# A change to a kernel

A Trainium2 kernel in raw Bass for eight cores. Each change is traced through the code before it is run; then its result is given, and at the end why.

## The inputs

From the reference program:

~~~python
D_MODEL = 1024
BATCH = 1
SEQ = 1024
DEPTH = 1
N_MIXERS = 2
N_CONV_LAYERS = (DEPTH + N_MIXERS - 1) // N_MIXERS
N_ATTN_LAYERS = DEPTH // N_MIXERS
CONV_KERNEL = 31
CONV_EXPAND = 2
HEAD_DIM = 128
HEADS_PER_GROUP = D_MODEL // HEAD_DIM
DILATED_GROUPS = ((128, 1), (512, 4), (2048, 16))
N_GROUPS = len(DILATED_GROUPS)
N_TOTAL_HEADS = N_GROUPS * HEADS_PER_GROUP
GROUP_WIDTH = HEADS_PER_GROUP * HEAD_DIM
QKV_WIDTH = N_GROUPS * 3 * GROUP_WIDTH
BLOCK = 128
ALIBI_MAX = 8.0
D_FF = 2816
FFN_KERNEL = 3
EPS = 1e-6
kernel_name = "hybrid_conformer_dilated_attn_convffn"
_drawn_inputs = setup_inputs
def setup_inputs(seed: int = 0) -> dict:
    key = jax.random.key(seed)
    ks = jax.random.split(key, 24)
    f32 = jnp.float32
    nrm = lambda k, shape, scale: jax.random.normal(k, shape, f32) * scale
    D, Lc, La = D_MODEL, N_CONV_LAYERS, N_ATTN_LAYERS
    return {
        "x": jax.random.normal(ks[0], (BATCH, SEQ, D), f32),
        "norm_mix": 1.0 + nrm(ks[1], (DEPTH, D), 0.02),
        "norm_ffn": 1.0 + nrm(ks[2], (DEPTH, D), 0.02),
        "cm_w_in": nrm(ks[3], (Lc, D, CONV_EXPAND * D), D ** -0.5),
        "cm_b_in": nrm(ks[4], (Lc, CONV_EXPAND * D), 0.02),
        "cm_dw": nrm(ks[5], (Lc, CONV_KERNEL, D), CONV_KERNEL ** -0.5),
        "cm_dw_b": nrm(ks[6], (Lc, D), 0.02),
        "cm_ln_g": 1.0 + nrm(ks[7], (Lc, D), 0.02),
        "cm_ln_b": nrm(ks[8], (Lc, D), 0.02),
        "cm_w_out": nrm(ks[9], (Lc, D, D), D ** -0.5),
        "cm_b_out": nrm(ks[10], (Lc, D), 0.02),
        "at_w_qkv": nrm(ks[11], (La, D, QKV_WIDTH), D ** -0.5),
        "at_q_norm": 1.0 + nrm(ks[12], (La, N_TOTAL_HEADS, HEAD_DIM), 0.02),
        "at_k_norm": 1.0 + nrm(ks[13], (La, N_TOTAL_HEADS, HEAD_DIM), 0.02),
        "at_w_out": nrm(ks[14], (La, GROUP_WIDTH, D), GROUP_WIDTH ** -0.5),
        "ff_w_up": nrm(ks[15], (DEPTH, D, 2 * D_FF), D ** -0.5),
        "ff_dw": nrm(ks[16], (DEPTH, FFN_KERNEL, 2 * D_FF), FFN_KERNEL ** -0.5),
        "ff_dw_b": nrm(ks[17], (DEPTH, 2 * D_FF), 0.02),
        "ff_w_down": nrm(ks[18], (DEPTH, D_FF, D), D_FF ** -0.5),
    }
def setup_inputs(seed=0):
    import zlib
    import numpy as np
    out = dict(_drawn_inputs(seed))
    spreads = {}
    factors = {'norm_mix': 4.163,
     'norm_ffn': 4.129,
     'cm_b_in': 4.276,
     'cm_ln_g': 4.179,
     'cm_ln_b': 5.058,
     'cm_b_out': 3.004,
     'ff_dw_b': 4.381,
     'cm_dw_b': 5.21}
    for name, (base, spread) in spreads.items():
        noise = np.random.default_rng([zlib.crc32(name.encode()), seed]).standard_normal(out[name].shape)
        drawn = base * np.exp(spread * noise) if base else spread * noise
        out[name] = __import__('jax').numpy.asarray(drawn.astype(out[name].dtype))
    for name, factor in factors.items():
        out[name] = (out[name] * factor).astype(out[name].dtype)
    return out
~~~

## The kernel

This version passes the check below.

~~~python
from contextlib import ExitStack
import concourse.bass as bass
from concourse import mybir
F32 = mybir.dt.float32
F32R = mybir.dt.float32r
ALU = mybir.AluOpType
ACT = mybir.ActivationFunctionType
P = 128
EPS = 1e-6
CORES = 8
PE_TILE = 6
def column_layout(KT, TAPS, NP, FFK):
    at, n = {}, 0
    for name, size in (("norm_mix", KT), ("norm_ffn", KT), ("b_in", 2 * KT), ("dw_b", KT), ("ln_g", KT), ("ln_b", KT),
                       ("b_out", KT), ("halo_mask", FFK - 1), ("dw", KT * TAPS), ("ff_dw", 2 * NP * FFK),
                       ("ff_dw_b", 2 * NP)):
        at[name] = n
        n += size
    return at, n
def conformer_ffn_core(nc, x, cols_in, w_in, w_out, w_up, w_down, out, TAPS, FFK):
    T, D = out.shape
    KT = D // P
    NP = w_up.shape[0]
    W = x.shape[2]
    TC = T + FFK - 1
    PAD = TAPS - 1
    HALO = W - T
    assert HALO == PAD + FFK - 1 and T == P and KT == 8 and w_in.shape[0] == KT
    at, NCOLS = column_layout(KT, TAPS, NP, FFK)
    EARLY = at["dw"] + TAPS
    FIRST_TAPS = (18, 19, 18, 19, 18, 19, 23, 20)
    PE_TAPS = FIRST_TAPS[PE_TILE]
    DVE_TILES = tuple(c for c in range(KT) if c != PE_TILE)
    POOL_SUMS = [0]
    for taps in FIRST_TAPS:
        POOL_SUMS.append(POOL_SUMS[-1] + TAPS - taps - 1)
    PRODUCTS_BEFORE = (0, 6, 19, 31, 44, 56, 69, 77)
    SQUARES_AFTER = (83, 89)
    GLU_AT = {0: {16: 1}, 1: {15: 2}, 2: {13: 3}, 3: {11: 4}, 4: {8: 5}, 5: {6: 6}}
    JOIN_AT, JOIN_POOL_AT = 1, 5
    RING = 6
    RMS1_AFTER = 6
    WARM_UPS, KEEP_WARM = 8, 8
    FIRST_GATE_AFTER = 5
    RESIDUALS_FIRST = 4
    SQUARES_FOLDED = {3: (1, 2, 3), 4: (4,), 5: (5,), 6: (6,)}
    SHIFT_TILES, SHIFT_AFTER = (0, 1, 2), 5
    SHIFT_PRODUCT = 66
    SHIFTED_LATE, SHIFT_AT = 5, (5, 11)
    STATS = (0, 1, 2, 3, 4, 5, 6, 7)
    BIG, SMALL = 8, 8
    CH = 1
    LAG = 2
    WD = LAG + 1
    NCH = KT // CH
    SUMMED, FOLDS = 2, 4
    HALVES = (slice(0, KT // 2), slice(KT // 2, KT))
    B_GATE, B_A, B_STAT, B_PECONV = 0, 2, 7, 0
    B_IDLE = 5
    B_CONV = (4, 5)
    B_MEAN, B_VAR, B_RMS2 = 6, 7, 4
    B_OUT = (0, 1, 2, 3, 4, 5, 4, 5)
    B_DOWN = 6
    UP_BANKS = 6
    ctx = ExitStack()
    with ctx:
        def sb(name, shape, dt=F32):
            return ctx.enter_context(nc.sbuf_tensor(name, shape, dt))
        def sem(name):
            return ctx.enter_context(nc.semaphore(name))
        xT = sb("xT", [P, KT, W])
        sq = sb("sq", [P, KT, W])
        xg = sb("xg", [P, KT, W])
        first_tile = sb("first_tile", [P, 2, W])
        hT = sb("hT", [P, KT, W])
        uT = sb("uT", [P, KT, W])
        vT = sb("vT", [P, KT, TC])
        zT = sb("zT", [P, KT, TC])
        x2T = sb("x2T", [P, KT, TC])
        std = sb("std", [P, W])
        rstd = sb("rstd", [P, W])
        sig = sb("sig", [P, 2, W])
        prods = sb("prods", [P, RING, TC])
        pool_acc = sb("pool_acc", [P, 2, TC])
        pool_sum = sb("pool_sum", [P, 2, TC])
        pe_part = sb("pe_part", [P, TC])
        neg_shift = sb("neg_shift", [P, TC])
        off_sq = sb("off_sq", [P, TC])
        var = sb("var", [P, TC])
        cols = sb("cols", [P, NCOLS])
        ones = sb("ones", [P, P])
        ident = sb("ident", [P, P])
        eps = sb("eps", [P, 1])
        unread = sb("unread", [P, 1])
        diag = sb("diag", [P, PE_TAPS, P])
        big = sb("big", [P, BIG, 2, KT, P])
        small = sb("small", [P, SMALL, D])
        wd_hi = sb("wd_hi", [P, WD, D], F32R)
        wd_lo = sb("wd_lo", [P, WD, D], F32R)
        y_g = sb("y_g", [P, 2, T])
        y_v = sb("y_v", [P, 2, T])
        silu_g = sb("silu_g", [P, 2, T])
        act = sb("act", [P, 2, T])
        act_hi = sb("act_hi", [P, LAG + 1, T], F32R)
        act_lo = sb("act_lo", [P, LAG + 1, T], F32R)
        out_sb = sb("out_sb", [P, D])
        ps = ctx.enter_context(nc.psum_tensor("ps", [P, 8, 512], F32))
        def col(name, n=0):
            o = at[name] + n
            return cols[:, o:o + 1]
        def tap_col(c, j):
            return col("dw", (0 if c == PE_TILE else c + (c < PE_TILE)) * TAPS + j)
        x_loaded = [sem(f"x_loaded{n}") for n in range(2)]
        cols_loaded, taps_loaded, stored = sem("cols_loaded"), sem("taps_loaded"), sem("stored")
        gate0_loaded = [sem(f"gate0_loaded{n}") for n in range(2)]
        big_loaded = [sem(f"big_loaded{n}") for n in range(BIG)]
        small_loaded = [sem(f"small_loaded{n}") for n in range(SMALL)]
        ones_ready, ident_zero, ident_ready, diag_ready = (
            sem("ones_ready"), sem("ident_zero"), sem("ident_ready"), sem("diag_ready"))
        x_folded, rms1_summed, std1_ready, rstd1_ready, h1_ready = (
            sem("x_folded"), sem("rms1_summed"), sem("std1_ready"), sem("rstd1_ready"), sem("h1_ready"))
        xg_ready, first_scaled = sem("xg_ready"), sem("first_scaled")
        gate_done, a_done, sig_raw, sig_ready, glu_ready = (
            sem("gate_done"), sem("a_done"), sem("sig_raw"), sem("sig_ready"), sem("glu_ready"))
        dve_tap = [sem("dve_tap_even"), sem("dve_tap_odd")]
        dve_conv, dve_joined, product_ready, pool_tap, pe_conv, pe_conv_out = (
            sem("dve_conv"), sem("dve_joined"), sem("product_ready"), sem("pool_tap"), sem("pe_conv"),
            sem("pe_conv_out"))
        shift_summed, shift_ready, shifted, part_shifted, v_squared, off_ready, squares_ready = (
            sem("shift_summed"), sem("shift_ready"), sem("shifted"), sem("part_shifted"), sem("v_squared"),
            sem("off_ready"), sem("squares_ready"))
        off_squared, centred, var_ready, std_ready, rstd_ready, scaled, z_ready = (
            sem("off_squared"), sem("centred"), sem("var_ready"), sem("std_ready"),
            sem("rstd_ready"), sem("scaled"), sem("z_ready"))
        out_done, x2_ready, x2_squared, x2_folded, rms2_summed, std2_ready, rstd2_raw, rstd2_ready, h2_ready = (
            sem("out_done"), sem("x2_ready"), sem("x2_squared"), sem("x2_folded"), sem("rms2_summed"),
            sem("std2_ready"), sem("rstd2_raw"), sem("rstd2_ready"), sem("h2_ready"))
        x2g_ready, first_up_ready = sem("x2g_ready"), sem("first_up_ready")
        up_g, up_v, g_first, v_first, g_second, v_second, g_taps, v_taps = (
            sem("up_g"), sem("up_v"), sem("g_first"), sem("v_first"), sem("g_second"), sem("v_second"),
            sem("g_taps"), sem("v_taps"))
        silu_ready, act_ready, act_hi_ready, act_lo_ready, wd_hi_ready, wd_lo_ready, down_done = (
            sem("silu_ready"), sem("act_ready"), sem("act_hi_ready"), sem("act_lo_ready"), sem("wd_hi_ready"),
            sem("wd_lo_ready"), sem("down_done"))
        summed = [sem(f"summed{n}") for n in range(2)]
        out_ready = [sem(f"out_ready{n}") for n in range(2)]
        def conv_slot(n, e):
            return ps[:, B_CONV[n % 2], e * 256:e * 256 + TC]
        shifted_ready, squared = {PE_TILE: (pe_conv_out, 1)}, {}
        for n, c in enumerate(DVE_TILES):
            shifted_ready[c] = (shifted, 1) if c < SHIFTED_LATE else (dve_conv, n + 1)
        for c in range(KT):
            squared[c] = max(c - SHIFTED_LATE + 2, 1)
        def up_tile(p, half):
            return first_tile[:, half, 0:TC] if p == 0 else ps[:, (2 * p + half) % UP_BANKS, 0:TC]
        block = ctx.enter_context(nc.Block())
        @block.sync
        def _(sp):
            def load_big(n, src):
                sp.dma_start(big[:, n % BIG].rearrange("p g k c -> p (g k c)"), src).then_inc(big_loaded[n % BIG], 16)
            def load_small(n, src):
                sp.dma_start(small[:, n % SMALL], src).then_inc(small_loaded[n % SMALL], 16)
            for n, k in enumerate(HALVES):
                sp.dma_start(xT[:, k, :], x[:, k, :]).then_inc(x_loaded[n], 16)
                sp.dma_start(big[:, 0, 0, k].rearrange("p k c -> p (k c)"),
                             w_in[0][:, n * D // 2:(n + 1) * D // 2]).then_inc(gate0_loaded[n], 16)
            sp.dma_start(big[:, 0, 1].rearrange("p k c -> p (k c)"), w_in[0][:, D:]).then_inc(big_loaded[0], 16)
            for c in range(1, KT):
                load_big(c, w_in[c])
                if c == 1:
                    sp.dma_start(cols[:, EARLY:], cols_in[:, EARLY:]).then_inc(taps_loaded, 16)
            for m in range(KT):
                load_small(m, w_out[m])
            for p in range(BIG):
                sp.wait_ge(a_done, p + 1)
                load_big(KT + p, w_up[p])
            for p in range(NP):
                if p < SMALL:
                    sp.wait_ge(out_done, p + 1)
                else:
                    sp.wait_ge(wd_lo_ready, p - SMALL + 1)
                load_small(KT + p, w_down[p])
                if p + BIG < NP:
                    sp.wait_ge(up_v, p + 1)
                    load_big(KT + BIG + p, w_up[p + BIG])
            sp.wait_ge(out_ready[0], 1)
            sp.dma_start(out[:, 0:D // 2], out_sb[:, 0:D // 2]).then_inc(stored, 16)
            sp.wait_ge(stored, 2 * 16)
        @block.gpsimd
        def _(pool):
            g = nc.gpsimd
            g.memset(ones[:, :], 1.0 / D).then_inc(ones_ready, 1)
            g.memset(eps[:, :], EPS).then_inc(ones_ready, 1)
            g.memset(ident[:, :], 0.0).then_inc(ident_zero, 1)
            pool.wait_ge(ident_zero, 1)
            g.affine_select(out=ident[:, :], in_=ident[:, :], compare_op=ALU.not_equal, fill=1.0, base=0,
                            pattern=[[-1, P]], channel_multiplier=1).then_inc(ident_ready, 1)
            pool.wait_ge(ident_ready, 1)
            pool.wait_ge(cols_loaded, 16)
            o = at["dw"]
            g.tensor_tensor(diag[:, :, :], ident[:, :].unsqueeze(1).broadcast_to([P, PE_TAPS, P]),
                            cols[:, o:o + PE_TAPS].unsqueeze(2).broadcast_to([P, PE_TAPS, P]),
                            ALU.mult).then_inc(diag_ready, 1)
            number = 0
            for c in range(KT):
                count = TAPS - FIRST_TAPS[c]
                for i in range(2, count + 1):
                    pool.wait_ge(product_ready, number + min(i + 1, count))
                    summed_so_far = POOL_SUMS[c] + (i - 2 if i == count else max(i - 3, 0))
                    if summed_so_far:
                        pool.wait_ge(pool_tap, summed_so_far)
                    acc = pool_acc[:, i % 2, :]
                    if i < count:
                        before = prods[:, (number + i - 2) % RING, :] if i < 4 else acc
                        ins = g.tensor_tensor(acc, before, prods[:, (number + i) % RING, :], ALU.add)
                    else:
                        n = DVE_TILES.index(c) if c != PE_TILE else 0
                        if n >= 2:
                            pool.wait_ge(dve_conv, n - 1)
                        dst = pe_part[:, :] if c == PE_TILE else pool_sum[:, n % 2, :]
                        ins = g.tensor_tensor(dst, pool_acc[:, 0, :], pool_acc[:, 1, :], ALU.add)
                    ins.then_inc(pool_tap, 1)
                number += count
                if c == PE_TILE:
                    pool.wait_ge(shift_ready, 1)
                    pool.wait_ge(pool_tap, POOL_SUMS[c + 1])
                    g.tensor_tensor(pe_part[:, :], pe_part[:, :], neg_shift[:, :], ALU.add).then_inc(part_shifted, 1)
            for p in range(NP):
                pool.wait_ge(wd_hi_ready, p + 1)
                g.tensor_tensor(wd_lo[:, p % WD, :], small[:, p % SMALL, :], wd_hi[:, p % WD, :].bitcast(F32),
                                ALU.subtract).then_inc(wd_lo_ready, 1)
        @block.scalar
        def _(a):
            s = nc.scalar
            a.dma_start(cols[:, 0:EARLY], cols_in[:, 0:EARLY]).then_inc(cols_loaded, 16)
            a.wait_ge(ones_ready, 2)
            def load_table(func):
                s.activation(unread[:, :], eps[:, :], func)
            load_table(ACT.Sqrt)
            a.wait_ge(x_loaded[0], 16)
            a.wait_ge(cols_loaded, 16)
            for k in range(KT):
                if k == KT // 2:
                    a.wait_ge(x_loaded[1], 16)
                s.activation(xg[:, k, :], xT[:, k, :], ACT.Copy, scale=col("norm_mix", k)).then_inc(xg_ready, 1)
            a.wait_ge(rms1_summed, 1)
            s.activation(std[:, :], ps[:, B_STAT, 0:W], ACT.Sqrt, bias=eps[:, :]).then_inc(std1_ready, 1)
            load_table(ACT.Sigmoid)
            def sigmoid(c):
                if c == 0:
                    a.wait_ge(first_scaled, 1)
                    gate = first_tile[:, 0, :]
                else:
                    a.wait_ge(gate_done, c + 1)
                    gate = ps[:, B_GATE + c % 2, 0:W]
                if c >= 2:
                    a.wait_ge(glu_ready, c - 1)
                s.activation(sig[:, c % 2, :], gate, ACT.Sigmoid,
                             bias=col("b_in", KT + c)).then_inc(sig_raw, 1)
                a.wait_ge(sig_raw, c + 1)
                s.activation(sig[:, c % 2, 0:HALO], sig[:, c % 2, 0:HALO], ACT.Copy,
                             scale=col("halo_mask")).then_inc(sig_ready, 1)
            products = [(c, i) for c in range(KT) for i in range(TAPS - FIRST_TAPS[c])]
            def product(number):
                c, i = products[number]
                j = FIRST_TAPS[c] + i
                if i == 0:
                    a.wait_ge(glu_ready, c + 1)
                if number >= RING:
                    m, k = products[number - RING]
                    a.wait_ge(pool_tap, POOL_SUMS[m] + (k - 1 if k >= 2 else k + 1))
                s.activation(prods[:, number % RING, :], uT[:, c, j:j + TC], ACT.Copy,
                             scale=tap_col(c, j)).then_inc(product_ready, 1)
            def shift():
                a.wait_ge(shift_summed, 1)
                s.activation(neg_shift[:, :], ps[:, B_MEAN, 0:TC], ACT.Copy,
                             scale=-KT / len(SHIFT_TILES)).then_inc(shift_ready, 1)
            def square(first, end):
                a.wait_ge(*shifted_ready[end - 1])
                s.activation(sq[:, first:end, 0:TC], vT[:, first:end, :], ACT.Square).then_inc(v_squared, 1)
            a.wait_ge(taps_loaded, 16)
            ends = PRODUCTS_BEFORE[1:] + (len(products),)
            for c in range(KT):
                sigmoid(c)
                for number in range(PRODUCTS_BEFORE[c], ends[c]):
                    product(number)
                    if number == SHIFT_PRODUCT:
                        shift()
                    if number == SQUARES_AFTER[0]:
                        square(0, SHIFTED_LATE)
                    if number == SQUARES_AFTER[1]:
                        square(SHIFTED_LATE, SHIFTED_LATE + 1)
            load_table(ACT.Sqrt)
            for c in range(SHIFTED_LATE + 1, KT):
                if c == PE_TILE:
                    a.wait_ge(pe_conv, 1)
                    s.activation(vT[:, c, :], ps[:, B_PECONV, 0:TC], ACT.Identity, bias=col("dw_b", c)).then_inc(pe_conv_out, 1)
                square(c, c + 1)
            a.wait_ge(off_ready, 1)
            s.activation(off_sq[:, :], ps[:, B_MEAN, 0:TC], ACT.Square).then_inc(off_squared, 1)
            a.wait_ge(var_ready, 1)
            s.activation(std[:, 0:TC], var[:, :], ACT.Sqrt, bias=eps[:, :]).then_inc(std_ready, 1)
            for k in range(KT):
                a.wait_ge(scaled, k // CH + 1)
                s.activation(zT[:, k, :], vT[:, k, :], ACT.Silu, scale=col("ln_g", k),
                             bias=col("ln_b", k)).then_inc(z_ready, 1)
            load_table(ACT.Sqrt)
            for m in range(KT):
                a.wait_ge(x2_ready, m + 1)
                s.activation(sq[:, m, 0:TC], x2T[:, m, :], ACT.Square).then_inc(x2_squared, 1)
                s.activation(xg[:, m, 0:TC], x2T[:, m, :], ACT.Copy, scale=col("norm_ffn", m)).then_inc(x2g_ready, 1)
            a.wait_ge(rms2_summed, 1)
            s.activation(std[:, 0:TC], ps[:, B_RMS2, 0:TC], ACT.Sqrt, bias=eps[:, :]).then_inc(std2_ready, 1)
            def split_down(p):
                a.wait_ge(small_loaded[p % SMALL], 16 * (p // SMALL + 2))
                if p >= WD:
                    a.wait_ge(down_done, p - WD + 1)
                s.activation(wd_hi[:, p % WD, :], small[:, p % SMALL, :], ACT.Copy).then_inc(wd_hi_ready, 1)
            for p in range(NP):
                split_down(p)
                for half, y, done, first in ((0, y_g, up_g, g_first), (1, y_v, up_v, v_first)):
                    f = p + half * NP
                    if p == 0:
                        a.wait_ge(first_up_ready, half + 1)
                    else:
                        a.wait_ge(done, p + 1)
                    if p >= 2:
                        a.wait_ge(act_ready, p - 1)
                    s.activation(y[:, p % 2, :], up_tile(p, half)[:, FFK - 1:], ACT.Identity,
                                 scale=col("ff_dw", (FFK - 1) * 2 * NP + f), bias=col("ff_dw_b", f)).then_inc(first, 1)
                a.wait_ge(g_taps, p + 1)
                s.activation(silu_g[:, p % 2, :], y_g[:, p % 2, :], ACT.Silu).then_inc(silu_ready, 1)
                a.wait_ge(act_ready, p + 1)
                if p > LAG:
                    a.wait_ge(down_done, p - LAG)
                s.activation(act_hi[:, p % (LAG + 1), :], act[:, p % 2, :], ACT.Copy).then_inc(act_hi_ready, 1)
            a.wait_ge(summed[1], 1)
            s.activation(out_sb[:, D // 2:], ps[:, B_DOWN + 1, :], ACT.Copy).then_inc(out_ready[1], 1)
            a.wait_ge(out_ready[1], 1)
            a.dma_start(out[:, D // 2:], out_sb[:, D // 2:]).then_inc(stored, 16)
        @block.vector
        def _(dve):
            v = nc.vector
            for n, k in enumerate(HALVES):
                dve.wait_ge(x_loaded[n], 16)
                v.tensor_tensor(sq[:, k, :], xT[:, k, :], xT[:, k, :], ALU.mult).then_inc(x_folded, 1)
            n, folds = KT // 2, 2
            while n >= SUMMED:
                dve.wait_ge(x_folded, folds)
                v.tensor_tensor(sq[:, 0:n, :], sq[:, 0:n, :], sq[:, n:2 * n, :], ALU.add).then_inc(x_folded, 1)
                n, folds = n // 2, folds + 1
            dve.wait_ge(std1_ready, 1)
            v.reciprocal(rstd[:, :], std[:, :]).then_inc(rstd1_ready, 1)
            dve.wait_ge(rstd1_ready, 1)
            dve.wait_ge(cols_loaded, 16)
            dve.wait_ge(x_loaded[0], 16)
            for k in range(KT):
                v.scalar_tensor_tensor(out=hT[:, k, :], in0=xT[:, k, :], scalar=col("norm_mix", k), in1=rstd[:, :],
                                       op0=ALU.mult, op1=ALU.mult).then_inc(h1_ready, 1)
                for after, half, bank, done in ((FIRST_GATE_AFTER, 0, B_GATE, gate_done), (KT - 1, 1, B_A, a_done)):
                    if k == after:
                        dve.wait_ge(done, 1)
                        v.tensor_tensor(first_tile[:, half, :], ps[:, bank, 0:W], rstd[:, :],
                                        ALU.mult).then_inc(first_scaled, 1)
            def glu(c):
                dve.wait_ge(sig_ready, c + 1)
                if c == 0:
                    dve.wait_ge(first_scaled, 2)
                    value = first_tile[:, 1, :]
                else:
                    dve.wait_ge(a_done, c + 1)
                    value = ps[:, B_A + c % 2, 0:W]
                v.scalar_tensor_tensor(out=uT[:, c, :], in0=value, scalar=col("b_in", c),
                                       in1=sig[:, c % 2, :], op0=ALU.add, op1=ALU.mult).then_inc(glu_ready, 1)
            next_glu = [0]
            def glu_up_to(c):
                while next_glu[0] <= c:
                    glu(next_glu[0])
                    next_glu[0] += 1
            def join(n, ends):
                c = DVE_TILES[n]
                for e in range(2):
                    dve.wait_ge(dve_tap[e], ends[e])
                other = conv_slot(n, FIRST_TAPS[c] % 2)
                v.tensor_tensor(vT[:, c, :], vT[:, c, :], other, ALU.add).then_inc(dve_joined, 1)
            def join_pool(n):
                c = DVE_TILES[n]
                dve.wait_ge(dve_joined, n + 1)
                dve.wait_ge(pool_tap, POOL_SUMS[c + 1])
                v.tensor_tensor(vT[:, c, :], vT[:, c, :], pool_sum[:, n % 2, :], ALU.add).then_inc(dve_conv, 1)
            dve.wait_ge(taps_loaded, 16)
            taps_done = [0, 0]
            for n, c in enumerate(DVE_TILES):
                glu_up_to(c)
                dve.wait_ge(glu_ready, c + 1)
                ends = tuple(taps_done)
                taps = FIRST_TAPS[c]
                for j in range(taps):
                    e = j % 2
                    if j >= 2:
                        dve.wait_ge(dve_tap[e], taps_done[e])
                    elif n >= 2:
                        dve.wait_ge(dve_joined, n - 1)
                    acc, src, w = conv_slot(n, e), uT[:, c, j:j + TC], tap_col(c, j)
                    if j == 0:
                        ins = v.tensor_scalar(acc, src, w, col("dw_b", c), ALU.mult, ALU.add)
                    elif j == 1 and c >= SHIFTED_LATE:
                        dve.wait_ge(shift_ready, 1)
                        ins = v.scalar_tensor_tensor(out=acc, in0=src, scalar=w, in1=neg_shift[:, :], op0=ALU.mult,
                                                     op1=ALU.add)
                    elif j == 1:
                        ins = v.tensor_scalar(acc, src, w, None, ALU.mult)
                    else:
                        dst = vT[:, c, :] if j == taps - 1 else acc
                        ins = v.scalar_tensor_tensor(out=dst, in0=src, scalar=w, in1=acc, op0=ALU.mult, op1=ALU.add)
                    ins.then_inc(dve_tap[e], 1)
                    taps_done[e] += 1
                    if n and j == JOIN_AT:
                        join(n - 1, ends)
                    if n and j == JOIN_POOL_AT:
                        join_pool(n - 1)
                    if (c, j) == SHIFT_AT:
                        dve.wait_ge(shift_ready, 1)
                        dve.wait_ge(dve_conv, n)
                        v_n = vT[:, 0:SHIFTED_LATE, :]
                        v.tensor_tensor(v_n, v_n, neg_shift[:, :].unsqueeze(1).broadcast_to([P, SHIFTED_LATE, TC]),
                                        ALU.add).then_inc(shifted, 1)
                    if j in GLU_AT.get(c, {}):
                        glu_up_to(GLU_AT[c][j])
            join(n, taps_done)
            join_pool(n)
            assert next_glu[0] == KT
            def over_tiles(ap, width=TC):
                return ap.unsqueeze(1).broadcast_to([P, CH, width])
            dve.wait_ge(squares_ready, 1)
            dve.wait_ge(off_squared, 1)
            v.tensor_tensor(var[:, :], ps[:, B_VAR, 0:TC], off_sq[:, :], ALU.subtract).then_inc(var_ready, 1)
            for n in range(NCH):
                v_n = vT[:, n * CH:(n + 1) * CH, :]
                v.tensor_tensor(v_n, v_n, over_tiles(ps[:, B_MEAN, 0:TC]), ALU.subtract).then_inc(centred, 1)
                if n == 0:
                    dve.wait_ge(std_ready, 1)
                    v.reciprocal(rstd[:, 0:TC], std[:, 0:TC]).then_inc(rstd_ready, 1)
                    dve.wait_ge(rstd_ready, 1)
                dve.wait_ge(centred, n + 1)
                v.tensor_tensor(v_n, v_n, over_tiles(rstd[:, 0:TC]), ALU.mult).then_inc(scaled, 1)
            for m in range(KT):
                dve.wait_ge(out_done, m + 1)
                v.scalar_tensor_tensor(out=x2T[:, m, :], in0=ps[:, B_OUT[m], 0:TC], scalar=col("b_out", m),
                                       in1=xT[:, m, PAD:], op0=ALU.add, op1=ALU.add).then_inc(x2_ready, 1)
                for k in SQUARES_FOLDED.get(m, ()):
                    dve.wait_ge(x2_squared, k + 1)
                    if k > 1:
                        dve.wait_ge(x2_folded, k - 1)
                    v.tensor_tensor(sq[:, 0, 0:TC], sq[:, 0, 0:TC], sq[:, k, 0:TC], ALU.add).then_inc(x2_folded, 1)
            dve.wait_ge(std2_ready, 1)
            dve.wait_ge(scaled, NCH)
            v.reciprocal(rstd[:, 0:TC], std[:, 0:TC]).then_inc(rstd2_raw, 1)
            o = at["halo_mask"]
            dve.wait_ge(rstd2_raw, 1)
            v.tensor_tensor(rstd[:, 0:FFK - 1], rstd[:, 0:FFK - 1], cols[:, o:o + FFK - 1], ALU.mult).then_inc(rstd2_ready, 1)
            dve.wait_ge(rstd2_ready, 1)
            dve.wait_ge(x2_ready, KT)
            for k in range(KT):
                v.scalar_tensor_tensor(out=hT[:, k, 0:TC], in0=x2T[:, k, :], scalar=col("norm_ffn", k),
                                       in1=rstd[:, 0:TC], op0=ALU.mult, op1=ALU.mult).then_inc(h2_ready, 1)
            for half, done in ((0, up_g), (1, up_v)):
                dve.wait_ge(done, 1)
                v.tensor_tensor(up_tile(0, half), ps[:, half, 0:TC], rstd[:, 0:TC], ALU.mult).then_inc(first_up_ready, 1)
            for p in range(NP):
                for half, y, first, second, taps in ((0, y_g, g_first, g_second, g_taps),
                                                     (1, y_v, v_first, v_second, v_taps)):
                    f, up = p + half * NP, up_tile(p, half)
                    y_p = y[:, p % 2, :]
                    dve.wait_ge(first, p + 1)
                    v.scalar_tensor_tensor(out=y_p, in0=up[:, 1:1 + T], scalar=col("ff_dw", 2 * NP + f), in1=y_p,
                                           op0=ALU.mult, op1=ALU.add).then_inc(second, 1)
                    dve.wait_ge(second, p + 1)
                    v.scalar_tensor_tensor(out=y_p, in0=up[:, 0:T], scalar=col("ff_dw", f), in1=y_p,
                                           op0=ALU.mult, op1=ALU.add).then_inc(taps, 1)
                dve.wait_ge(silu_ready, p + 1)
                dve.wait_ge(v_taps, p + 1)
                if p >= 2:
                    dve.wait_ge(act_lo_ready, p - 1)
                v.tensor_tensor(act[:, p % 2, :], silu_g[:, p % 2, :], y_v[:, p % 2, :], ALU.mult).then_inc(act_ready, 1)
                dve.wait_ge(act_hi_ready, p + 1)
                v.tensor_tensor(act_lo[:, p % (LAG + 1), :], act[:, p % 2, :], act_hi[:, p % (LAG + 1), :].bitcast(F32),
                                ALU.subtract).then_inc(act_lo_ready, 1)
            dve.wait_ge(summed[0], 1)
            v.tensor_copy(out_sb[:, 0:D // 2], ps[:, B_DOWN, :]).then_inc(out_ready[0], 1)
        @block.tensor
        def _(pe):
            mm = nc.tensor.matmul
            def keep_busy(times):
                for n in range(times):
                    mm(ps[:, B_IDLE, 0:P], ones[:, :], ones[:, :], start=True, stop=True)
            pe.wait_ge(ones_ready, 2)
            keep_busy(WARM_UPS)
            def rms1():
                pe.wait_ge(ones_ready, 2)
                pe.wait_ge(x_folded, FOLDS)
                for k in range(SUMMED):
                    ins = mm(ps[:, B_STAT, 0:W], ones[:, :], sq[:, k, :], start=(k == 0), stop=(k == SUMMED - 1))
                ins.then_inc(rms1_summed, 1)
            for c in range(KT):
                for half, bank, signal in ((0, B_GATE, gate_done), (1, B_A, a_done)):
                    if c or half:
                        pe.wait_ge(big_loaded[c], 16)
                    if c >= 2:
                        pe.wait_ge(glu_ready, c - 1)
                    for k in range(KT):
                        if c == half == 0:
                            pe.wait_ge(gate0_loaded[k * 2 // KT], 16)
                            pe.wait_ge(xg_ready, k + 1)
                        if c == 1 and half == 0:
                            pe.wait_ge(h1_ready, k + 1)
                        ins = mm(ps[:, bank + c % 2, 0:W], big[:, c % BIG, half, k, :], (hT if c else xg)[:, k, :],
                                 start=(k == 0), stop=(k == KT - 1))
                        if c == half == 0 and k == RMS1_AFTER:
                            rms1()
                    ins.then_inc(signal, 1)
                if c == SHIFT_AFTER:
                    pe.wait_ge(dve_conv, len(SHIFT_TILES))
                    for k in SHIFT_TILES:
                        ins = mm(ps[:, B_MEAN, 0:TC], ones[:, :], vT[:, k, :], start=(k == SHIFT_TILES[0]),
                                 stop=(k == SHIFT_TILES[-1]))
                    ins.then_inc(shift_summed, 1)
            def stats():
                for c in STATS:
                    start, stop = c == STATS[0], c == STATS[-1]
                    if c not in SHIFT_TILES:
                        pe.wait_ge(*shifted_ready[c])
                        off = mm(ps[:, B_MEAN, 0:TC], ones[:, :], vT[:, c, :], start=(c == off_tiles[0]), stop=stop)
                    pe.wait_ge(v_squared, squared[c])
                    squares = mm(ps[:, B_VAR, 0:TC], ones[:, :], sq[:, c, 0:TC], start=start, stop=stop)
                    if stop:
                        off.then_inc(off_ready, 1)
                        squares.then_inc(squares_ready, 1)
            off_tiles = [c for c in STATS if c not in SHIFT_TILES]
            pe.wait_ge(diag_ready, 1)
            pe.wait_ge(glu_ready, PE_TILE + 1)
            for j in range(PE_TAPS):
                mm(ps[:, B_PECONV, 0:TC], diag[:, j, :], uT[:, PE_TILE, j:j + TC], start=(j == 0), stop=False)
            pe.wait_ge(ident_ready, 1)
            pe.wait_ge(part_shifted, 1)
            mm(ps[:, B_PECONV, 0:TC], ident[:, :], pe_part[:, :], start=False, stop=True).then_inc(pe_conv, 1)
            pe.wait_ge(shift_ready, 1)
            stats()
            keep_busy(KEEP_WARM)
            def out_tile(m, k):
                ins = mm(ps[:, B_OUT[m], 0:TC], small[:, m, k * P:(k + 1) * P], zT[:, k, :],
                         start=(k == 0), stop=(k == KT - 1))
                if k == KT - 1:
                    ins.then_inc(out_done, 1)
            for m in range(KT):
                pe.wait_ge(small_loaded[m], 16)
            for k in range(KT):
                pe.wait_ge(z_ready, k + 1)
                for m in range(KT // 2):
                    out_tile(m, k)
            for m in range(KT // 2, KT):
                if m >= 6:
                    pe.wait_ge(x2_ready, m - 1)
                for k in range(KT):
                    out_tile(m, k)
            def residual(tiles):
                for k in tiles:
                    pe.wait_ge(x2_ready, k + 1)
                    n = k * P % 512
                    mm(ps[:, B_DOWN + k * P // 512, n:n + P], x2T[:, k, FFK - 1:], ident[:, :], start=(n == 0), stop=False,
                       is_transpose=True, skip_group_check=True)
            pe.wait_ge(x2_folded, KT - 2)
            mm(ps[:, B_RMS2, 0:TC], ones[:, :], sq[:, 0, 0:TC], start=True, stop=False)
            pe.wait_ge(ident_ready, 1)
            residual(range(RESIDUALS_FIRST))
            pe.wait_ge(x2_squared, KT)
            mm(ps[:, B_RMS2, 0:TC], ones[:, :], sq[:, KT - 1, 0:TC], start=False, stop=True).then_inc(rms2_summed, 1)
            residual(range(RESIDUALS_FIRST, KT))
            def up(p):
                pe.wait_ge(big_loaded[p % BIG], 16 * (p // BIG + 2))
                for half, signal, free in ((0, up_g, g_taps), (1, up_v, v_taps)):
                    if p >= UP_BANKS // 2:
                        pe.wait_ge(free, p - UP_BANKS // 2 + 1)
                    for k in range(KT):
                        h2 = hT[:, k, 0:TC]
                        if p == 0:
                            pe.wait_ge(x2g_ready, k + 1)
                            h2 = xg[:, k, 0:TC]
                        elif p == 1 and half == 0:
                            pe.wait_ge(h2_ready, k + 1)
                        ins = mm(ps[:, (2 * p + half) % UP_BANKS, 0:TC], big[:, p % BIG, half, k, :], h2,
                                 start=(k == 0), stop=(k == KT - 1))
                    ins.then_inc(signal, 1)
            def down(p, banks=(0, 1)):
                pe.wait_ge(wd_lo_ready, p + 1)
                pe.wait_ge(act_hi_ready, p + 1)
                for n in banks:
                    c = slice(n * 512, (n + 1) * 512)
                    for i, (lhs, rhs) in enumerate(((act_hi, wd_hi), (act_hi, wd_lo), (act_lo, wd_hi))):
                        if i == 2:
                            pe.wait_ge(act_lo_ready, p + 1)
                        ins = mm(ps[:, B_DOWN + n, :], lhs[:, p % (LAG + 1), :], rhs[:, p % WD, c], start=False,
                                 stop=(p == NP - 1 and i == 2), skip_group_check=True)
                    if p == NP - 1:
                        ins.then_inc(summed[n], 1)
                return ins
            for p in range(NP):
                up(p)
                if p >= LAG:
                    down(p - LAG).then_inc(down_done, 1)
            for n in range(2):
                for p in range(NP - LAG, NP):
                    down(p, (n,))
def kernel(x, norm_mix, norm_ffn, cm_w_in, cm_b_in, cm_dw, cm_dw_b, cm_ln_g, cm_ln_b, cm_w_out, cm_b_out,
           at_w_qkv, at_q_norm, at_k_norm, at_w_out, ff_w_up, ff_dw, ff_dw_b, ff_w_down):
    import numpy as np
    import concourse.bacc as bacc
    from concourse.bass_utils import run_bass_kernel_spmd
    seq, d = x.shape[1:]
    taps, ffk, ff = cm_dw.shape[1], ff_dw.shape[1], ff_w_down.shape[1]
    kt, npair, t = d // P, ff // P, seq // CORES
    halo = taps - 1 + ffk - 1
    w = t + halo
    def columns(vec):
        return np.asarray(vec).reshape(-1, P).T
    w_in = np.asarray(cm_w_in)[0].reshape(kt, P, 2, kt, P)[:, :, ::-1].transpose(3, 1, 2, 0, 4).reshape(kt, P, -1)
    w_out = np.asarray(cm_w_out)[0].reshape(kt, P, kt, P).transpose(2, 1, 0, 3).reshape(kt, P, -1)
    w_up = np.asarray(ff_w_up)[0].reshape(kt, P, 2, npair, P).transpose(3, 1, 2, 0, 4).reshape(npair, P, -1)
    w_down = np.asarray(ff_w_down)[0].reshape(npair, P, d)
    tiles = [PE_TILE] + [c for c in range(kt) if c != PE_TILE]
    dw = np.asarray(cm_dw)[0].reshape(taps, kt, P).transpose(2, 1, 0)[:, tiles].reshape(P, -1)
    shared = {k: np.ascontiguousarray(v) for k, v in
              (("w_in", w_in), ("w_out", w_out), ("w_up", w_up), ("w_down", w_down))}
    x_padded = np.concatenate([np.zeros((halo, d), np.float32), np.asarray(x)[0]], axis=0)
    in_maps = []
    for core in range(CORES):
        mask = np.full((P, ffk - 1), 0.0 if core == 0 else 1.0, np.float32)
        table = np.concatenate(
            [columns(norm_mix), columns(norm_ffn), columns(cm_b_in), columns(cm_dw_b), columns(cm_ln_g),
             columns(cm_ln_b), columns(cm_b_out), mask, dw, columns(ff_dw), columns(ff_dw_b)], axis=1)
        x_core = x_padded[core * t:core * t + w].reshape(w, kt, P).transpose(2, 1, 0)
        arrays = {"x": np.ascontiguousarray(x_core), "cols": np.ascontiguousarray(table), **shared}
        in_maps.append({f"in_{k}": v for k, v in arrays.items()})
    nc = bacc.Bacc("TRN2", target_bir_lowering=False)
    aps = {k: nc.dram_tensor(f"in_{k}", v.shape, F32, kind="ExternalInput").ap() for k, v in arrays.items()}
    out = nc.dram_tensor("out", (t, d), F32, kind="ExternalOutput").ap()
    conformer_ffn_core(nc, aps["x"], aps["cols"], aps["w_in"], aps["w_out"], aps["w_up"], aps["w_down"], out,
                       taps, ffk)
    r = run_bass_kernel_spmd(nc, in_maps, core_ids=list(range(CORES)))
    return np.concatenate([r.results[core]["out"] for core in range(CORES)], axis=0).reshape(x.shape)
~~~

## The check

Each version is built for the chip and then run in the instruction-level simulator with its race detector on. The run must end, and the outputs must be finite and agree with the reference within bounds. A version can fail by a data race, a semaphore race, a deadlock, NaN or inf, wrong values, a read of memory that it has not written, or a refusal by the build. The simulator fills memory that was never written with NaN and refuses most reads of bytes that still belong to an earlier tile. The race detector takes semaphore waits and drains, with what follows from them, as order. Queue order serves between TensorE's matmuls and transposes, except in the row-tile case below; on another engine it does not order a compute instruction's write after an earlier compute instruction's read, whatever the distance. It also counts as data races, when nothing orders them, two engines on one PSUM bank and 32-partition quadrant, reads included; two matmuls from different row tiles of one tiling mode into one bank and quadrant; and two Pool instructions in which different Q7 cores both read or both write the same 16 partitions, the cores being counted from each operand's start partition. A wait on an engine's compute instruction covers its earlier compute instructions. Most reads of SBUF or PSUM bytes last written under another tensor's name are refused, padding included.

## Change 1, to the kernel above

~~~diff
--- before.py
+++ after.py
@@ -41,6 +41,7 @@
     RING = 6
     RMS1_AFTER = 6
     WARM_UPS, KEEP_WARM = 8, 8
+    PACED_IN, PACE = 3, 4
     FIRST_GATE_AFTER = 5
     RESIDUALS_FIRST = 4
     SQUARES_FOLDED = {3: (1, 2, 3), 4: (4,), 5: (5,), 6: (6,)}
@@ -90,6 +91,7 @@
         cols = sb("cols", [P, NCOLS])
         ones = sb("ones", [P, P])
         ident = sb("ident", [P, P])
+        zeros = sb("zeros", [P, W])
         eps = sb("eps", [P, 1])
         unread = sb("unread", [P, 1])
         diag = sb("diag", [P, PE_TAPS, P])
@@ -115,6 +117,7 @@
         gate0_loaded = [sem(f"gate0_loaded{n}") for n in range(2)]
         big_loaded = [sem(f"big_loaded{n}") for n in range(BIG)]
         small_loaded = [sem(f"small_loaded{n}") for n in range(SMALL)]
+        zeros_ready = sem("zeros_ready")
         ones_ready, ident_zero, ident_ready, diag_ready = (
             sem("ones_ready"), sem("ident_zero"), sem("ident_ready"), sem("diag_ready"))
         x_folded, rms1_summed, std1_ready, rstd1_ready, h1_ready = (
@@ -192,6 +195,7 @@
             g.memset(ones[:, :], 1.0 / D).then_inc(ones_ready, 1)
             g.memset(eps[:, :], EPS).then_inc(ones_ready, 1)
             g.memset(ident[:, :], 0.0).then_inc(ident_zero, 1)
+            g.memset(zeros[:, :], 0.0).then_inc(zeros_ready, 1)
             pool.wait_ge(ident_zero, 1)
             g.affine_select(out=ident[:, :], in_=ident[:, :], compare_op=ALU.not_equal, fill=1.0, base=0,
                             pattern=[[-1, P]], channel_multiplier=1).then_inc(ident_ready, 1)
@@ -494,8 +498,11 @@
             def keep_busy(times):
                 for n in range(times):
                     mm(ps[:, B_IDLE, 0:P], ones[:, :], ones[:, :], start=True, stop=True)
+            def rest(bank, width):
+                mm(ps[:, bank, 0:width], zeros[:, 0:P], zeros[:, 0:width], start=False, stop=False)
             pe.wait_ge(ones_ready, 2)
             keep_busy(WARM_UPS)
+            pe.wait_ge(zeros_ready, 1)
             def rms1():
                 pe.wait_ge(ones_ready, 2)
                 pe.wait_ge(x_folded, FOLDS)
@@ -514,6 +521,8 @@
                             pe.wait_ge(xg_ready, k + 1)
                         if c == 1 and half == 0:
                             pe.wait_ge(h1_ready, k + 1)
+                        if (c or half) and c < PACED_IN and k % PACE == PACE - 1:
+                            rest(bank + c % 2, W)
                         ins = mm(ps[:, bank + c % 2, 0:W], big[:, c % BIG, half, k, :], (hT if c else xg)[:, k, :],
                                  start=(k == 0), stop=(k == KT - 1))
                         if c == half == 0 and k == RMS1_AFTER:
@@ -548,6 +557,8 @@
             stats()
             keep_busy(KEEP_WARM)
             def out_tile(m, k):
+                if k % PACE == PACE - 1:
+                    rest(B_OUT[m], TC)
                 ins = mm(ps[:, B_OUT[m], 0:TC], small[:, m, k * P:(k + 1) * P], zT[:, k, :],
                          start=(k == 0), stop=(k == KT - 1))
                 if k == KT - 1:
~~~

### Trace

1. The diff, hunk by hunk.
- `PACED_IN, PACE = 3, 4`: two Python constants.
- `zeros = sb("zeros", [P, W])`: a new fp32 SBUF tensor, W = 128 + 32 = 160.
- `zeros_ready = sem("zeros_ready")`: a new semaphore.
- Pool: one memset of `zeros`, placed between the `ident` memset and `pool.wait_ge(ident_zero, 1)`.
- PE: `rest(bank, width)`, a matmul with `start=False, stop=False`, and one wait on `zeros_ready` after the warm-ups.
- Input projection: `rest(bank + c % 2, W)` before some matmuls; banks 0 to 3.
- `out_tile`: `rest(B_OUT[m], TC)` before some matmuls; banks 0 to 5, TC = 130.

2. Space. `zeros` adds 640 bytes per partition. The large tensors are `big` 65536, `small` 32768, `wd_hi` and `wd_lo` 24576 together, `diag` 23 * 512 = 11776, five [8,160] tensors 25600, and three [8,130] tensors 12480. With the rest the old sum is 198112 bytes and the new one 198752. The Trainium skill's SBUF page gives about 208 KiB usable, 212992 bytes, so more than 13 KiB remains. One more semaphore, on roughly a hundred, stays below the 256 on the core, of which some are reserved.

3. Who writes `zeros` before PE reads it? `g.memset(zeros[:, :], 0.0).then_inc(zeros_ready, 1)` writes all 160 columns on 128 partitions. `rest` reads `zeros[:, 0:P]` and `zeros[:, 0:width]`, with width 160 or 130, both inside. `pe.wait_ge(zeros_ready, 1)` precedes the first projection matmul and so every `rest`. Nothing writes `zeros` again. The semaphore has one increment and one wait value, so the wait cannot be met in another way.

4. Does the Pool insertion disturb its neighbours? The memset before it writes `ident`, and the affine_select after it touches only `ident`, still behind `pool.wait_ge(ident_zero, 1)`. `zeros` shares no bytes with either. The memset has no wait ahead of it, so PE's wait on it cannot form a cycle.

5. Are the operands legal? The stationary operand is [128,128] fp32 and the moving one [128,160] or [128,130] fp32, both in SBUF from partition 0. The output is one bank of PSUM, with at most 160 of its 512 columns. It is a full-array matmul, so no second row tile appears.

6. Could a `rest` open a group or accumulate onto stale data? With PACE = 4 the condition `k % PACE == PACE - 1` holds for k = 3 and 7 only. At k = 0 the normal matmul runs with `start=(k == 0)` over the same columns 0:W. So by k = 3 the bits of those columns are set in all four quadrants, and the PSUM page says that a matmul without first_mm adds where the bit is set. It adds 0 * 0 summed over 128 rows, which is zero. At k = 7 the `rest` comes before the stop matmul, so the group is still open.

7. Trips of the projection. c = 0, half 0: `(c or half)` is 0, no rest, and `rms1()` after k = 6 is untouched. c = 0, half 1: rest on bank 2 at k = 3, 7. c = 1: banks 1 and 3. c = 2: banks 0 and 2, after `pe.wait_ge(glu_ready, 1)`. c = 3 to 7: `c < PACED_IN` is false. In each case the bank equals the one in the following `mm`, so no neighbour's group is hit.

8. Can a reader of a bank collide with the added write? Readers of banks 0 to 3 wait for `gate_done` or `a_done`, attached through `ins.then_inc(signal, 1)` to the k = 7 matmul. `rest` returns nothing and does not replace `ins`; it is issued before that last matmul. PE matmuls complete in program order, so the signal covers it. Previous readers, such as DVE reading bank 2 for `first_scaled`, are finished: the c = 2 wait on `glu_ready` needs glu(0), which waited on `first_scaled` 2. That wait precedes k = 0 and therefore k = 3.

9. `out_tile`, first loop: k outer, m = 0 to 3 inner. At k = 3 the order is rest bank 0, mm bank 0, rest bank 1, mm bank 1 and so on; each bank was opened at k = 0, and the four groups lie in different banks. Second loop: m = 4, 5 use banks 4, 5. m = 6, 7 reuse them after `pe.wait_ge(x2_ready, m - 1)`, values 5 and 6, meaning tiles 4 and 5 were read. The width TC matches the group's columns. `out_done` still hangs on the k = 7 matmul, after the rest.

10. Other groups. `stats` uses banks 6 and 7, `keep_busy` bank 5 before `out_tile(4, ...)`, and the down groups banks 6 and 7; no `rest` reaches any of them while open.

11. Weighing. No fault is found. The riskiest new access is the accumulating `rest` into a live group; it is closed by k = 3 and 7 lying between `start=(k == 0)` and the matmul that signals, and by zero operands behind `pe.wait_ge(zeros_ready, 1)`. The forecast is that the version passes, with the values unchanged.

Verdict before the run: it passes the check (chance of passing: 96 in 100).

### Result

The version passed the check. It also gave the right result on a Trainium2 chip.

## Why change 1 passed

A near version failed with a data race:

~~~text
PsumBankConflict: PSUM bank conflict (core 0): PE WRITE(ps) and the earlier DVE READ(ps) both use PSUM bank 6, partitions 0-31, and nothing orders them: the earlier instruction is DVE instruction #176 and engine PE is only synchronized with DVE instructions through #173.
Prior Instruction I-1471 : DVE TensorTensor out=[dt.float32@vT_set+260:[[1040, 128], [1, 130]]] in=[dt.float32@vT_set+260:[[1040, 128], [1, 130]], dt.float32@ps_set+3072:[[4096, 128], [1, 130]]] op=AluOpType.subtract  update:S[centred]++1
[cut]
~~~

From that version to this one (the hunks that bear on the fault; 3 others are left out):

~~~diff
--- before.py
+++ after.py
@@ -59,5 +59,4 @@
     B_GATE, B_A, B_STAT, B_PECONV = 0, 2, 7, 0
     B_IDLE = 5
-    B_PACE, PACE_AT = 6, 256
     B_CONV = (4, 5)
     B_MEAN, B_VAR, B_RMS2 = 6, 7, 4
@@ -500,8 +499,6 @@
                 for n in range(times):
                     mm(ps[:, B_IDLE, 0:P], ones[:, :], ones[:, :], start=True, stop=True)
-            def rest(times):
-                for n in range(times):
-                    mm(ps[:, B_PACE, PACE_AT:PACE_AT + PACE_COLS], zeros[:, :], zeros[:, 0:PACE_COLS], start=True,
-                       stop=True)
+            def rest(bank, width):
+                mm(ps[:, bank, 0:width], zeros[:, 0:P], zeros[:, 0:width], start=False, stop=False)
             pe.wait_ge(ones_ready, 2)
             keep_busy(WARM_UPS)
@@ -561,4 +558,6 @@
             keep_busy(KEEP_WARM)
             def out_tile(m, k):
+                if k % PACE == PACE - 1:
+                    rest(B_OUT[m], TC)
                 ins = mm(ps[:, B_OUT[m], 0:TC], small[:, m, k * P:(k + 1) * P], zT[:, k, :],
                          start=(k == 0), stop=(k == KT - 1))
@@ -571,5 +570,4 @@
                 for m in range(KT // 2):
                     out_tile(m, k)
-                rest(1)
             for m in range(KT // 2, KT):
                 if m >= 6:
@@ -577,6 +575,4 @@
                 for k in range(KT):
                     out_tile(m, k)
-                    if k % 4 == 3:
-                        rest(1)
             def residual(tiles):
                 for k in tiles:
~~~

The easiest place to break is the PSUM target of the added matmul. `rest(B_OUT[m], TC)` writes the very bank and columns of the `mm` that follows it, and only at k = 3 and 7. The matmul with `start=(k == 0)` has already written that bank, so `rest` needs no order that the group does not already need. It precedes the k = 7 matmul that raises `out_done`, so readers wait for it too. `rest(bank + c % 2, W)` fits the input projection in the same way.

The PSUM page says that a matmul without first_mm adds where the bit is set. The k = 0 matmul set those bits, and the operands are zeros.

The near version wrote `B_PACE`, bank 6, from column 256 (`PACE_AT`) on. Bank 6 is `B_MEAN`, which DVE still reads in the centring subtracts. The message's operand `vT_set+260` is tile 2 (2 * 130), the third subtract. PE, synchronized through #173, was likely at the `rest(1)` after k = 0: `z_ready` 1 stands on the first `scaled`, while #176 comes later. Other columns do not help, since the rule of the message and the PSUM page is bank and quadrant. Choosing `B_OUT[m]` removes that pair.

The trace in hindsight. Steps 6, 8 and 9 decided it: `rest` falls between the k = 0 matmul and the signalling k = 7 matmul of its own group. The recount agrees: 198112 and 198752 bytes, about 14,000 bytes free of about 208 KiB, rests at k = 3 and 7, `x2_ready` 5 and 6. Step 10 tested bank 6 only for open groups, not for DVE's reads in the centring; that is sufficient, since no `rest` names bank 6. Step 9 did not list the earlier readers of banks 0 to 5, but the k = 0 matmul meets those first. The pass and the right result on the chip settle the zero accumulation there as well.

To carry over. When filler matmuls are added to pace TensorE, check which engine may still be reading the target bank and quadrant, whatever the columns. Zero operands accumulated into the group's own bank, after its start matmul and before the signalling one, need no new wait on that bank's readers.
